# A change to a kernel

A Trainium2 kernel in raw Bass. Each change is traced through the code before it is run; then its result is given, and at the end why.

## The inputs

From the reference program:

~~~python
D_MODEL = 1024
BATCH = 1
SEQ = 512
DEPTH = 2
GRID_W = 64
CTX_LEN = 256
EPS = 1e-6
LN_EPS = 64e-5
MIX_W = D_MODEL
CHUNK = 128
A_GROUPS = 4
A_WIDTH = MIX_W // 2
A_GDIM = A_WIDTH // A_GROUPS
B_HEAD = 64
B_WIDTH = MIX_W // 2
B_HEADS = B_WIDTH // B_HEAD
DECAY_LORA = 64
AAA_LORA = 64
GATE_LORA = 128
C_WIDTH = MIX_W
C_HEADS = 4
C_HEAD = C_WIDTH // C_HEADS
QKV_BLOCK = 4
C_CHUNK = 128
D_FF = 2816
N_EVEN = (DEPTH + 1) // 2
N_ODD = DEPTH // 2
AB_IN = 2 * A_WIDTH + 3 * B_WIDTH + 2 * DECAY_LORA + 2 * AAA_LORA + GATE_LORA
C_IN = 2 * C_WIDTH + 4 * C_HEADS
_first_inputs = first_inputs
_narrow_inputs = first_inputs
DN_HEADS = 4
DN_DK = 128
DN_DV = 128
DN_QK = DN_HEADS * DN_DK
DN_V = DN_HEADS * DN_DV
DN_CONV = 5
CHUNK_2 = 64
N_DIR = 2
CF_WIDTH = 512
CF_CONV = 31
N_BRANCH = 2
D_IN = sum(SIZES)
_drawn_inputs = setup_inputs
def setup_inputs(seed=0):
    out = dict(first_inputs(seed))
    for name, value in second_inputs(seed + 1).items():
        if name != "x":
            out[name + "_2"] = value
    return out
def setup_inputs(seed=0):
    import zlib
    import numpy as np
    out = dict(_drawn_inputs(seed))
    spreads = {}
    factors = {'dn_norm_w_2': 3.445,
     'cf_conv_b_2': 8.0,
     'cf_ln_w_2': 5.789,
     'cf_ln_b_2': 8.0,
     'gate_b_2': 8.0}
    for name, (base, spread) in spreads.items():
        noise = np.random.default_rng([zlib.crc32(name.encode()), seed]).standard_normal(out[name].shape)
        drawn = base * np.exp(spread * noise) if base else spread * noise
        out[name] = __import__('jax').numpy.asarray(drawn.astype(out[name].dtype))
    for name, factor in factors.items():
        out[name] = (out[name] * factor).astype(out[name].dtype)
    return out
~~~

## The kernel

This version passes the check below. Parts that the changes do not touch are left out, as marked.

~~~python
from contextlib import ExitStack, contextmanager
import math
import concourse.bass as bass
from concourse import mybir
F32 = mybir.dt.float32
F32R = mybir.dt.float32r
U32 = mybir.dt.uint32
ALU = mybir.AluOpType
ACT = mybir.ActivationFunctionType
AX = mybir.AxisListType.X
P = 128
D = 1024
KD = D // P
CTX, LAT = 256, 512
T = CTX + LAT
# ... lines 16 to 19 left out
RC = 64
# ... lines 21 to 35 left out
def rwkv_constants():
# ... lines 37 to 39 left out
    before = [s < t, s > t]
    incl = [s <= t, s >= t]
    parts = [before[0], incl[0], before[1], incl[1]]
    both = lambda a: np.where(np.arange(P)[:, None] < RC, a[0], a[1])
    parts.append(both(before))
    for lv in range(5):
        w = 1 << lv
        parts.append(both([before[1], before[0]]) & (s // (2 * w) == t // (2 * w)) & (s // w != t // w))
    for d in range(2):
        parts.append(before[d] & (s // 32 != t // 32))
    pos = np.arange(T)[None, :] % RC
    parts.append(np.broadcast_to(pos != 0, (P, T)))
    return np.concatenate([np.asarray(x, np.float32) for x in parts], 1)
def delta_constants():
# ... lines 54 to 57 left out
    for d in range(2):
        incl = (s <= t) if d == 0 else (s >= t)
        parts.append(incl)
    for d in range(2):
        incl = (s <= t) if d == 0 else (s >= t)
        parts.append(np.where(incl, 0.0, NEG))
    near = 32 * (s // 32) + np.arange(32)[None, :]
    for d in range(2):
        strict = (near < s) if d == 0 else (near > s)
        for lv in range(5):
            w = 1 << lv
            parts.append(strict & (near // (2 * w) == s // (2 * w)) & (near // w != s // w))
    parts.append(near == s)
    parts.append(s // 4 == t // 4)
# ... lines 72 to 82 left out
        self.sem = sem
# ... lines 84 to 86 left out
        if who.turn is None or self not in who.per:
            return k
        return who.turn * who.per[self] + k
    def skip(self, who, n):
        self.seen[who.name] = self.seen.get(who.name, 0) + n
# ... lines 92 to 97 left out
    def wait_ge(self, sig, n=1):
        self.e.wait_ge(sig.sem, sig.due(self, n))
# ... lines 100 to 117 left out
def build(nc, A, out, ctx):
    SIGNALS.clear()
    V, S, G, M = nc.vector, nc.scalar, nc.gpsimd, nc.tensor
    def signal(name):
        q = Signal(ctx.enter_context(nc.semaphore(name)))
        q.label = name
        SIGNALS.append(q)
        return q
    def sb(name, n):
        return ctx.enter_context(nc.sbuf_tensor(name, [P, n], F32))
    def parts_at(name, n, before=0):
# ... lines 129 to 137 left out
    for i in range(SLOTS):
        ring_low.append(parts_at(f"ring_low{i}", 8 * P))
        ring.append(sb(f"ring{i}", 8 * P))
# ... lines 141 to 145 left out
    xT = x_all[:, :].rearrange("p (k t) -> p k t", k=KD)
    hT = h_all[:, :].rearrange("p (k t) -> p k t", k=KD)
    hlT = h_low[:, :].rearrange("p (k t) -> p k t", k=KD)
    ones, ident, halves, ident64 = gen[:, 0:P], gen[:, P:2 * P], gen[:, 2 * P:3 * P], gen[:, 3 * P:3 * P + 64]
    ARENA = (nc.sbuf_bytes_remaining - 512) // 4
# ... lines 151 to 180 left out
    cc_low = x_low[:, :].rearrange("p (k t) -> p k t", k=KD)[:, :, 0:CTX].rearrange("p (i a) t -> p i a t", a=2)
    arena = sb("arena", ARENA)
    banks = ctx.enter_context(nc.psum_tensor("bank", [P, 8 * 512], F32))
    psum = [banks[:, 512 * i:512 * i + 512] for i in range(8)]
    class Room:
        def __init__(self, at=0, end=ARENA, where=arena):
            self.at, self.end, self.where = at, end, where
        def take(self, n):
            self.at += n
            assert self.at <= self.end, (self.at, self.end)
            return self.where[:, self.at - n:self.at]
    def cols(name, at=0, n=1):
        return vec[:, COL[name] + at:COL[name] + at + n]
    BOTH = [(0, CTX), (CTX, LAT)]
    LATENT = [(CTX, LAT)]
    def bank_of(pair, seg):
        return psum[2 * pair + (seg[0] == 0)][:, 0:seg[1]]
    landed = [signal(f"block_landed{i}") for i in range(SLOTS)]
    item_done = signal("block_used")
    tile_read = signal("tile_read")
    inputs_in = signal("inputs_in")
    extra_in = signal("extra_in")
    phase_done = signal("phase_done")
    sq_ready = signal("squares_ready")
    sum_ready = signal("sums_ready")
# ... lines 206 to 212 stand in the diff
    pool_step = signal("pool_step")
    block_seen = signal("block_seen")
    split_ready = signal("split_ready")
    made = signal("dve_made")
    made_act = signal("act_made")
    prod = signal("product_ready")
    prod_act = signal("product_ready_act")
    to_act = signal("dve_to_act")
    to_dve = signal("act_to_dve")
    room_dve = signal("room_from_dve")
    room_pe = signal("banks_free")
    group_read = signal("group_read")
    bonus_read = signal("bonus_read")
    def link(e, step, ins):
        ins.then_inc(step.sem, 1)
        e.wait_ge(step)
    def loaded(e, n):
        e.e.wait_ge(extra_in.sem, 16 * n)
    def phase(e):
        if e.name != "sp":
            e.e.drain().then_inc(phase_done.sem, 1)
        e.wait_ge(phase_done, 4)
    def weights_sp(sp, w, n, start=0):
        def one(src, slot):
            sp.wait_ge(item_done)
            sp.e.dma_start(ring[slot][:, :], src).then_inc(landed[slot].sem, 16)
        n -= start
        turns = n // SLOTS if n >= 2 * SLOTS else 0
        if turns:
            with sp.repeat(turns, {item_done: SLOTS}) as i:
                for j in range(SLOTS):
                    one(w[bass.ds(i * SLOTS + (j + start), 1)].rearrange("a p n -> (a p) n"), (sp.items + j) % SLOTS)
        for j in range(turns * SLOTS, n):
            one(w[start + j], (sp.items + j) % SLOTS)
        sp.items += n
    def split_pool(pool, n, high, start, early=0, early_parts=0):
        pool.items = start
        for i in range(SLOTS):
            landed[i].seen["pool"] = 16 * ((start - i + SLOTS - 1) // SLOTS)
        def one(j):
            slot = (start + j) % SLOTS
            w, wh = ring[slot][:, :], high[slot]
            pool.wait_ge(landed[slot], 16)
            pool.e.sem_inc(block_seen.sem, 1)
            link(pool, pool_step, G.tensor_scalar(wh, w, 1.0, 0.0, ALU.mult, ALU.add))
            G.tensor_tensor(ring_low[slot][:, :], w, wh.bitcast(F32), ALU.subtract).then_inc(split_ready.sem, 1)
        if early:
            pool.wait_ge(split_go)
            for j in range(SLOTS):
                if j == early:
                    pool.e.wait_ge(h_ready.sem, early_parts + KD)
                one(j)
            n -= SLOTS
        turns = n // SLOTS
        with pool.repeat(turns, {pool_step: SLOTS, **{landed[i]: 16 for i in range(SLOTS)}}):
            for j in range(SLOTS):
                one(j)
        for j in range(turns * SLOTS, n):
            one(j)
    def split_product_pe(pe, n, high, xh, xl, segs, between=None, lead=None):
        def one(tile, slot, j=0):
            pe.wait_ge(tile_read)
            pe.wait_ge(split_ready)
            landed[slot].skip(pe, 16)
            wl, wh = ring_low[slot], high[slot]
# ... lines 278 to 296 left out
    def first_two_pe(pe, high, xh, xl):
        for seg in reversed(BOTH):
# ... lines 299 to 339 left out
    block_starts = {}
    def product_pe(pe, n, rhs, segs, parts=(8,), loop=True, last_part=None):
# ... lines 342 to 378 left out
        act.tiles += n
    norm_cols, spare = small[:, 64:70], small[:, 80:81]
    RT = banks[:, 3328:4096]
    y_squared, y_summed, y_scaled = signal("y_squared"), signal("y_squares_summed"), signal("y_scaled")
    x_squared, cols_ready, rt_spread = signal("x_squared"), signal("norm_columns_ready"), signal("norm_spread")
    part_made, part_split = signal("operand_part_made"), signal("operand_part_high_ready")
    h_ready, split_go = signal("operand_parts_ready"), signal("split_may_begin")
    def extent(segs):
        return segs[0][0], segs[-1][0] + segs[-1][1]
    def token_sums_pe(pe, k, n, t, segs):
        lo, hi = extent(segs)
        for c in range(lo // P, hi // P):
            ins = M.matmul(psum[4][:, n * c + k:n * c + k + 1], t[:, P * c:P * c + P], ones[:, 0:1], start=True, stop=True)
        if k == n - 1:
            ins.then_inc(sum_ready.sem, 1)
    def norm_spread_pe(pe, segs):
        lo, hi = extent(segs)
        pe.wait_ge(cols_ready)
# ... lines 397 to 402 stand in the diff
        pe.wait_ge(y_squared, KD)
        token_sums_pe(pe, 1, 2, sq(KD - 1), segs)
    def x_sum_pe(pe, k, segs):
        pe.wait_ge(x_squared)
        token_sums_pe(pe, k, KD, hT[:, k, :], segs)
    x_row_banks = lambda seg: psum[4][0:1, 256:256 + seg[1]] if seg[0] == 0 else psum[5][0:1, 0:seg[1]]
    x_row = hT[0:1, 0, :]
    row_ready = signal("norm_row_ready")
    def x_norm_pe(pe, segs):
        lo, hi = extent(segs)
        for k in range(KD):
            pe.wait_ge(x_squared)
            for seg in segs:
                ins = M.matmul(x_row_banks(seg), ones[:, 0:1], hT[:, k, seg[0]:seg[0] + seg[1]], start=k == 0, stop=k == KD - 1)
        ins.then_inc(sum_ready.sem, 1)
        pe.wait_ge(row_ready)
        for c in range(lo // P, hi // P):
            ins = M.matmul(psum[4][:, c:c + 1], x_row[:, P * c:P * c + P], ones[0:1, 0:1], start=True, stop=True)
        ins.then_inc(sum_ready.sem, 1)
        norm_spread_pe(pe, segs)
    def norm_root_act(act, segs):
        lo, hi = extent(segs)
        S.activation(spare, ones[:, 0:1], ACT.Sqrt)
        act.wait_ge(ms_ready)
# ... lines 427 to 435 stand in the diff
        if between:
            between()
        norm_root_act(act, segs)
    def x_row_dve(dve, segs):
        dve.wait_ge(sum_ready)
        for seg in segs:
            ins = V.tensor_copy(x_row[:, seg[0]:seg[0] + seg[1]], x_row_banks(seg))
        ins.then_inc(row_ready.sem, 1)
    def norm_roots_dve(dve, segs, n):
        lo, hi = extent(segs)
        a, b = lo // P, hi // P
        t = norm_cols[:, a:b]
        dve.wait_ge(sum_ready)
        sums = psum[4][:, n * a:n * b]
        if n > 1:
            link(dve, dve_step, V.tensor_reduce(t, sums.rearrange("p (c k) -> p c k", k=n), AX, ALU.add))
            sums = t
        V.tensor_scalar(t, sums, 1.0 / D, EPS, ALU.mult, ALU.add).then_inc(ms_ready.sem, 1)
        dve.wait_ge(root_ready)
# ... lines 455 to 462 stand in the diff
            if k:
                dve.wait_ge(y_scaled)
                V.tensor_tensor(xT[:, k - 1, lo:hi], xT[:, k - 1, lo:hi], y(k - 1)[:, lo:hi], ALU.add)\
                    .then_inc(to_act.sem, 1)
    def prenorm_split_dve(dve, segs, high):
        lo, hi = extent(segs)
        x_row_dve(dve, segs)
        norm_roots_dve(dve, segs, 1)
        for at, n in reversed(segs):
            tokens = slice(at, at + n)
            for k in range(KD + 1):
                if k < KD:
                    V.tensor_tensor(hT[:, k, tokens], xT[:, k, tokens], RT[:, tokens], ALU.mult).then_inc(scaled.sem, 1)
                if k:
                    dve.wait_ge(to_dve)
                    V.tensor_tensor(hlT[:, k - 1, tokens], hT[:, k - 1, tokens], high[:, k - 1, tokens].bitcast(F32),
                                    ALU.subtract).then_inc(h_ready.sem, 1)
    def prenorm_split_act(act, order, which, high):
        for seg in order:
            at = slice(seg[0], seg[0] + seg[1])
            for k in range(KD):
                act.wait_ge(scaled)
                for out in (high, hT):
                    ins = S.activation(out[:, k, at], hT[:, k, at], ACT.Identity, bias=mod_col(which + 1, k, seg),
# ... lines 487 to 502 left out
    def ada_rows(n):
        return ada_keep_rows if n else arena[:, 0:512]
    def ada_group(pe, g):
        n = ada_set(g)
        lo, hi = ADA_SETS[n]
# ... lines 508 to 524 left out
        lo, hi = ADA_SETS[n]
# ... lines 526 to 531 left out
    def first_norm_pe(pe):
        pe.wait_ge(ada_clear, 2)
        for g in range(ADA_FIRST):
            if g == 2:
                pe.wait_ge(y_summed)
                sq_ready.skip(pe, KD)
                token_sums_pe(pe, 0, 1, hT[:, 0, :], BOTH)
# ... lines 539 to 542 left out
    def first_norm_act(act):
        for k in range(KD):
            S.activation(hT[:, k, :], xT[:, k, :], ACT.Square).then_inc(sq_ready.sem, 1)
        norm_root_act(act, BOTH)
        ada_keep(act, 0)
        act.wait_ge(to_act)
        prenorm_split_act(act, BOTH, 0, hh_ab)
    def first_norm_dve(dve):
        dve.wait_ge(sq_ready)
        for k in range(1, KD):
            dve.wait_ge(sq_ready)
            ins = V.tensor_tensor(hT[:, 0, :], hT[:, 0, :], hT[:, k, :], ALU.add)
# ... lines 555 to 558 left out
        for at, n in BOTH:
            for k in range(KD):
                V.tensor_tensor(hT[:, k, at:at + n], xT[:, k, at:at + n], RT[:, at:at + n], ALU.mult).then_inc(scaled.sem, 1)
        ada_dve(dve, psum[3], 0, 4 * ADA_FIRST)
        modv_first_dve().then_inc(to_act.sem, 1)
        for at, n in BOTH:
            for k in range(KD):
                dve.wait_ge(to_dve)
                V.tensor_tensor(hlT[:, k, at:at + n], hT[:, k, at:at + n], hh_ab[:, k, at:at + n].bitcast(F32),
# ... lines 568 to 653 left out
    ada_first_slot = ada_slot[2:4] + [arena[:, 512 + 1024 * i:1536 + 1024 * i] for i in range(8)] + \
                     [arena[:, 4 * J4 + 1024 * i:4 * J4 + 1024 * i + 1024] for i in range(6)]
    def raw_seg(p, seg, tap):
        at = (0 if seg[0] == 0 else CTX + 1) + tap
# ... lines 658 to 727 left out
    def mixer_ab_in_act(act):
# ... lines 729 to 759 left out
        for i in range(12):
# ... lines 761 to 770 left out
            if 0 <= j < 4:
                if j >= 2:
                    act.wait_ge(kk_summed)
                S.activation(bprod[j % 2], kT[:, j, :], ACT.Square, scale=cols("b_kk", j)).then_inc(kk_squared.sem, 1)
# ... lines 775 to 779 left out
    def mixer_ab_in_dve(dve):
        for p in range(2):
            for at in (0, CTX + 1, T + 2):
# ... lines 783 to 832 left out
            link(dve, group_read, ins)
            link(dve, dve_step, V.tensor_tensor(uT[:, g, :], uT[:, g, :], vz, ALU.mult))
    LORA = [(0, 1, j) for j in range(4)] + [(1, 0, j) for j in range(4)] + [(1, 1, j) for j in range(4)] + \
           [(2, 0, j) for j in range(4)]
    NCH = T // RC
    HALF = (slice(0, 64), slice(64, 128))
    VTOK = [ring[n // 4][:, 256 * (n % 4):256 * (n % 4) + 256].rearrange("p (j v) -> p j v", j=4) for n in range(NCH)]
    values_turned, bonus_made, bonus_summed = signal("values_turned"), signal("bonus_made"), signal("bonus_summed")
    bonus_added = signal("bonus_added")
    def lora_pe(pe):
        def spread_kk(j):
            if j == 0:
                pe.wait_ge(cols_ready)
            else:
                pe.wait_ge(kk_read)
            for c in range(6):
                for h in range(2):
                    at = 12 * j + 2 * c + h
# ... lines 851 to 856 stand in the diff
            if pair >= 2:
                pe.wait_ge(room_pe)
            for n in (2 * pair, 2 * pair + 1):
                for j in range(4):
                    for h in HALF:
                        at = 256 * (n % 2) + 64 * j
                        ins = M.matmul(psum[6 + pair % 2][h, at:at + 64], vT[h, j, n * RC:(n + 1) * RC], ident64[h],
                                       start=True, stop=True)
            ins.then_inc(values_turned.sem, 1)
        for kind, d, j in LORA:
            rows = lora_rows(kind, d)
            pe.wait_ge(tile_read)
            for seg in BOTH:
                ins = M.matmul(bank_of(pe.tiles % 2, seg), loraw[rows, 512 * kind + P * j:512 * kind + P * j + P],
                               lora[rows, kind, seg[0]:seg[0] + seg[1]], start=True, stop=True)
            ins.then_inc(prod_act.sem, 1)
            pe.tiles += 1
        for j in range(4):
# ... lines 875 to 901 left out
    def lora_dve(dve):
        link(dve, dve_step, V.tensor_scalar(small[:, 48:52], cols("b_ka", 0, 4), -1.0, 1.0, ALU.mult, ALU.add))
        for j in range(4):
            dve.wait_ge(rt_spread)
# ... lines 906 to 962 left out
    def four(bank, at=0):
# ... lines 964 to 1270 left out
    def rwkv_pool(pool):
        for i in range(NCH):
            for s in range(2):
                if i:
                    pool.wait_ge(p_done, 1 if s else 9)
                G.tensor_copy(X[:, 2 * s:2 * s + 2].rearrange("p j h t -> p (j h) t"),
# ... lines 1277 to 1316 left out
    def ab_out_act(act):
        first, keep_tile = block_starts["ab_out"], keep_squared(yT_l0, sq_l0, BOTH, 2)
# ... lines 1319 to 1324 left out
    def ab_out_dve(dve):
        first, total = block_starts["ab_out"], sq_l0(0)
        for n in range(KD):
            if n + 2 < KD:
                split_low_dve(dve, first + n + 2, wh_a)
            if 1 <= n < KD - 1:
                dve.wait_ge(y_squared, 2 if n == 1 else 1)
                ins = V.tensor_tensor(total, total, sq_l0(n), ALU.add)
# ... lines 1333 to 1337 left out
    def rwkv_out_dve(dve):
# ... lines 1339 to 1342 left out
        spread = lambda a: ystat[:, a:a + 48].unsqueeze(2).to_broadcast([P, 48, RC])
        link(dve, dve_step, V.tensor_tensor(y, y, spread(0), ALU.subtract))
# ... lines 1345 to 1349 left out
        V.tensor_tensor(y, y, spread(48), ALU.mult).then_inc(made.sem, 1)
# ... lines 1351 to 1369 left out
    yT_l0 = lambda k: (rT, vT)[k // 4][:, k % 4, :]
    sq_l0 = lambda k: GT[k // 4][:, k % 4, :]
    def keep(dst, segs, func=ACT.Identity):
# ... lines 1373 to 1377 left out
    def keep_squared(dst, sq, segs, which):
        def evict(i, p):
            for seg in segs:
                ins = S.activation(sq(i)[:, seg[0]:seg[0] + seg[1]], bank_of(p, seg), ACT.Square)
# ... lines 1382 to 1390 left out
    line = [froom.take(CTX + 2) for _ in range(2)]
# ... lines 1392 to 1404 left out
    def hf_high(k):
        for where, n in ((hf_parts[0], 5), (hf_parts[1], 6), (hlT, 4), (hh_ffn, 4), (x_low[:, :].rearrange("p (k t) -> p k t", k=KD), 4)):
            if k < n:
                return where[:, 2 * k:2 * k + 2, 0:CTX]
            k -= n
    two = lambda t: t.rearrange("p (a t) -> p a t", a=2)
    def latent_down_pe(pe):
        block_starts["down", 1] = pe.items
        split_parts_pe(pe, KD, wh_ffn, lambda k, seg: (hf_high(k), hf_part(k)[:, CTX:T]), LATENT, DOWN, h_ready)
    def hf_high_act(act, t):
        act.wait_ge(part_made)
        S.activation(hf_high(t), two(hf[:, t, CTX:T]), ACT.Identity).then_inc(part_split.sem, 1)
    def hf_low_dve(dve, t):
        dve.wait_ge(part_split)
        V.tensor_tensor(two(hf_part(t)[:, CTX:T]), two(hf[:, t, CTX:T]), hf_high(t).bitcast(F32), ALU.subtract)\
            .then_inc(h_ready.sem, 1)
    def latent_down_act(act):
        first, keep_tile = block_starts["down", 1], keep_squared(lambda k: hT[:, k, :], lambda k: fsq[:, k, :], LATENT, 5)
# ... lines 1423 to 1426 left out
            act.wait_ge(item_done, 3)
            keep_tile(n, act.tiles % 2).then_inc(tile_read.sem, 1)
            act.tiles += 1
            if n < KD - 1:
                split_high_act(act, first + 3 * n + 5, wh_ffn)
    def latent_down_dve(dve):
        first, total = block_starts["down", 1], fsq[:, 0, CTX:T]
        for n in range(KD):
            for b in range(2):
                if n < KD - 1:
                    split_low_dve(dve, first + 3 * n + 3 + b, wh_ffn)
            if 1 <= n < KD - 1:
                dve.wait_ge(y_squared, 2 if n == 1 else 1)
                ins = V.tensor_tensor(total, total, fsq[:, n, CTX:T], ALU.add)
                if n < KD - 2:
                    link(dve, dve_step, ins)
                else:
                    ins.then_inc(y_summed.sem, 1)
# ... lines 1445 to 1451 stand in the diff
    def f_high_of(k):
        return f_high[0][:, k - 8, :] if k < 16 else f_high[1][:, k - 16, :]
    DOWN_ORDER = [(0, 0), (1, 0), (0, 1), (0, 2), (1, 1), (1, 2)] + [(n, b) for n in range(2, KD) for b in range(3)]
    def full_down_pe(pe):
        block_starts["down", 0] = pe.items
        pe.e.wait_ge(pair_free.sem, 2 + 8)
        for n, b in DOWN_ORDER:
            slot = pe.items % SLOTS
            if b == 0:
                pe.wait_ge(tile_read)
                pe.wait_ge(landed[slot], 16)
            else:
                pe.wait_ge(split_ready)
                landed[slot].skip(pe, 16)
            for q in range(DOWN[b]):
                k, at = 8 * b + q, slice(q * P, q * P + P)
                if b and n == 0:
                    pe.wait_ge(h_ready)
# ... lines 1470 to 1484 left out
    def full_down_act(act):
        first, keep_tile = block_starts["down", 0], keep_squared(lambda k: hT[:, k, :], down_sq, BOTH, 5)
        parts = [i for i, (n, b) in enumerate(DOWN_ORDER) if b]
        def split(i):
            if parts[i] != 2 and parts[i] - 1 not in parts:
                landed[(first + parts[i] - 1) % SLOTS].skip(act, 16)
            split_high_act(act, first + parts[i], wh_ffn)
        for k in range(8, 16):
            f_high_act(act, k)
        blocks_from(act, first)
        for i in range(2):
            landed[(first + i) % SLOTS].skip(act, 16)
            split(i)
        act.wait_ge(pair_free, 2)
        for k in range(16, KF):
            f_high_act(act, k)
        for n in range(KD):
            if n < KD - 1:
# ... lines 1503 to 1514 stand in the diff
            dve.wait_ge(part_split)
            V.tensor_tensor(hf_part(k), hf[:, k, :], f_high_of(k).bitcast(F32), ALU.subtract).then_inc(h_ready.sem, 1)
        parts = [i for i, (n, b) in enumerate(DOWN_ORDER) if b]
        for k in range(8, 16):
            if k in (9, 11):
                split_low_dve(dve, first + parts[(k - 9) // 2], wh_ffn)
            low(k)
        for k in range(16, KF):
            low(k)
        for n in range(KD):
            if n < KD - 1:
# ... lines 1526 to 1532 stand in the diff
        y_squared.skip(dve, 1)
    def grid_at(q, dy, dx):
        return grid[q][:, dy:dy + ROWS, dx:dx + COLS]
    def ffn_act(act, layer, segs):
        lo, hi = segs[0][0], segs[-1][0] + segs[-1][1]
        with act.repeat(KF // 2, {item_done: 4, conv_ready: 2, pair_free: 2}) as t:
            for q in range(2):
                act.wait_ge(item_done)
                act.wait_ge(pair_free)
                par = (act.tiles + 2 * q) % 2
                for seg in segs:
                    if seg[0]:
                        ins = S.activation(grid_at(q, 1, 1), bank_of(par, seg).rearrange("p (r c) -> p r c", c=COLS),
                                           ACT.Identity)
                    else:
                        ins = S.activation(line[q][:, 1:1 + CTX], bank_of(par, seg), ACT.Identity)
                ins.then_inc(tile_read.sem, 1)
# ... lines 1550 to 1558 left out
    def ffn_dve(dve, layer, segs):
# ... lines 1560 to 1562 left out
        dve.e.sem_inc(pair_free.sem, 2)
        lo, hi = segs[0][0], segs[-1][0] + segs[-1][1]
        taps = [(dy, dx) for dy in (1, 0, 2) for dx in (0, 1, 2)]
        with dve.repeat(KF // 2, {tile_read: 4, dve_step: 18, gelu_ready: 2}) as t:
            for q in range(2):
                w = lambda dy, dx: vec[:, bass.ds(t * 2 + (COL["ffn_conv"] + KF * (9 * layer + 3 * dy + dx) + q), 1)]
                dve.wait_ge(tile_read, 2)
                for n, (dy, dx) in enumerate(taps):
                    for seg in segs:
# ... lines 1572 to 1574 left out
                        elif dy == 1:
                            a = line[q][:, dx:dx + CTX]
# ... lines 1577 to 1589 left out
                dve.e.sem_inc(pair_free.sem, 1)
# ... lines 1591 to 1593 left out
    grid_room = lambda q: conv[q][:, CTX:T].rearrange("p (r c) -> p r c", c=COLS)
    A_BANK, B_BANK = (psum[6], psum[7]), (psum[4], psum[5])
    def latent_up_pe(pe):
        def product(bank, slot, lead=None):
# ... lines 1598 to 1600 left out
            for k in range(KD):
# ... lines 1602 to 1604 left out
                xh, xl = hh_ffn[:, k, CTX:T], hlT[:, k, CTX:T]
# ... lines 1606 to 1631 left out
    def latent_up_act(act, first):
        act.wait_ge(grid_clear)
        for t in range(KF):
# ... lines 1635 to 1647 left out
            S.activation(conv[q][:, CTX:T], conv[q][:, CTX:T], ACT.Gelu_apprx_tanh,
# ... lines 1649 to 1654 left out
    def latent_up_dve(dve, first):
# ... lines 1656 to 1661 left out
        def gate(t):
            dve.wait_ge(gelu_done)
            dve.wait_ge(item_done, 2)
            V.tensor_tensor(hf[:, t, CTX:T], conv[t % 2][:, CTX:T], B_BANK[t % 2], ALU.mult).then_inc(pair_done.sem, 1)
            dve.wait_ge(pair_done)
            dve.e.sem_inc(part_made.sem, 1)
# ... lines 1668 to 1722 left out
    states = [arena[:, KD * LAT:KD * LAT + 8 * VONE].rearrange("p (h a v) -> p a h v", h=4, a=2), vtk[:, 0:2]]
    assert 8 * VONE <= KD * (T - LAT) + CTX
    def state(d, h):
        return states[d][:, :, h, :]
    def first_state(h):
        return xT[:, 2 * h:2 * h + 2, 0:256]
# ... lines 1729 to 1736 left out
        for n, segs in ((7, BOTH), (8, LATENT)):
# ... lines 1738 to 1747 left out
    def mlstm_in_act(act):
# ... lines 1749 to 1753 left out
        for k in range(KD):
            act.wait_ge(to_act)
# ... lines 1756 to 1767 left out
        act.wait_ge(to_act)
# ... lines 1769 to 1771 left out
        act.wait_ge(to_act)
# ... lines 1773 to 1787 left out
    def mlstm_in_dve(dve):
        for k in range(KD):
            dve.wait_ge(tile_read)
            shift3_dve(dve, xmT[:, k, :], xcT[:, k, :], lambda tap: cols("c_conv", 8 * tap + k), BOTH, dve_step)\
                .then_inc(to_act.sem, 1)
        gate_rows_dve(dve)
        tile_read.skip(dve, 8)
    def gate_rows_dve(dve):
# ... lines 1796 to 1798 left out
        V.tensor_copy(RX[r, :], RX[64:128, :]).then_inc(to_act.sem, 1)
# ... lines 1800 to 1803 left out
        V.tensor_scalar(RW[r, :], RW[r, :], 1.0, None, ALU.add).then_inc(to_act.sem, 1)
# ... lines 1805 to 1837 left out
        V.tensor_tensor(chunks(RK), chunks(RA), per(6), ALU.subtract).then_inc(to_act.sem, 1)
    def mlstm_mid_pe(pe):
        block_starts["qkv"] = tile_read.seen["pe"]
        for n in range(KD):
# ... lines 1842 to 1853 left out
            for m in range(2):
                ins = M.matmul(psum[2 * p + m][:, :], w[:, P * m:P * m + P], xcT[:, n, CTX:T], start=True, stop=True)
# ... lines 1856 to 1860 left out
    def mlstm_mid_act(act):
        for n in range(KD):
# ... lines 1863 to 1876 left out
            if n == 1:
                r = slice(0, 64)
                act.wait_ge(to_act)
# ... lines 1880 to 1886 left out
    def qstage(n):
        return arena[:, n * LAT:n * LAT + LAT]
    def mlstm_mid_dve(dve):
# ... lines 1890 to 1892 left out
        V.tensor_copy(ctk.rearrange("p c q d h -> p (c q d h)"), psum[6][:, 0:192]).then_inc(to_act.sem, 1)
        tile_read.skip(dve, 23)
    weights_made = signal("qkv_weights_made")
    def mlstm_weights_pool(pool):
        loaded(pool, 9)
        for n in range(KD):
            if n >= 2:
                pool.e.wait_ge(tile_read.sem, block_starts["qkv"] + 3 * n - 1)
            for a in range(3):
                ins = G.tensor_tensor(bdm[n % 2][:, P * a:P * a + P].rearrange("p (g o) -> p g o", o=4),
# ... lines 1903 to 1953 left out
    def head_squares_act(u):
        i, d, h = UNITS[u]
        c = mchunk(d, i) - 2
        return S.activation(sq_scratch[u % 2], hacc[:, c, 256 * h:256 * h + 256], ACT.Square,
                            accum_out=mstat[:, 4 * c + h:4 * c + h + 1])
    def mlstm_scan_act(act):
        def keys_and_weights(u):
# ... lines 1961 to 1967 left out
            if c >= 2:
                act.wait_ge(to_act)
# ... lines 1970 to 1991 left out
        act.wait_ge(to_act)
# ... lines 1993 to 1999 left out
    def mlstm_scan_dve(dve):
# ... lines 2001 to 2019 left out
        def distances(u):
            i, d, h = UNITS[u]
            if mchunk(d, i) >= 2:
                dve.wait_ge(prod)
                V.tensor_tensor(tb[u % 2], ROWS_IN[u % 2][:, P:2 * P], neg128[d], ALU.subtract).then_inc(to_act.sem, 1)
# ... lines 2025 to 2036 left out
        def divisor(u):
            i, d, h = UNITS[u]
            c, den, total = mchunk(d, i), dens[u % 2], t1b[u % 2][:, 256:257]
# ... lines 2040 to 2042 left out
            link(dve, dve_step, V.tensor_scalar(den[:, 0:1], total, -1.0, ctk[:, c, 2, d, h:h + 1], ALU.mult, ALU.max))
            link(dve, dve_step, V.tensor_tensor(den[:, 0:1], den[:, 0:1], total, ALU.max))
# ... lines 2045 to 2079 left out
    def c_out_dve(dve):
        first, total = block_starts["c_out"], ysq1[:, 0, CTX:T]
        for n in range(KD):
            if n + 2 < KD:
                split_low_dve(dve, first + n + 2, wh_c)
            if 1 <= n < KD - 1:
                dve.wait_ge(y_squared, 2 if n == 1 else 1)
                ins = V.tensor_tensor(total, total, ysq1[:, n, CTX:T], ALU.add)
# ... lines 2088 to 2102 left out
    def mlstm_out_act(act):
# ... lines 2104 to 2108 left out
        for n in range(KD):
            S.activation(xcT[:, n, CTX:T], xcT[:, n, CTX:T], ACT.Identity, scale=cols("c_skip", n))\
# ... lines 2111 to 2113 left out
    def mlstm_out_dve(dve):
# ... lines 2115 to 2123 left out
        for n in range(KD):
            dve.wait_ge(prod)
            dve.wait_ge(to_dve)
            t = xcT[:, n, CTX:T]
# ... lines 2128 to 2168 left out
    ccT = xT[:, :, 0:CTX].rearrange("p (i a) t -> p i a t", a=2)
# ... lines 2170 to 2197 left out
    def delta_split_act(act, ready, high):
        for k in range(KD):
            if ready:
                act.wait_ge(to_act)
            S.activation(high[:, k, :], hT[:, k, CTX:T], ACT.Identity).then_inc(to_dve.sem, 1)
    def delta_split_dve(dve, high, low):
        for k in range(KD):
            dve.wait_ge(to_dve)
            ins = V.tensor_tensor(low(k), hT[:, k, CTX:T], high[:, k, :].bitcast(F32), ALU.subtract)
# ... lines 2207 to 2225 left out
    def delta_in_pe(pe, l):
        block_starts["delta", l] = pe.items
        def ab_strips():
            loaded(pe, 12 + 2 * l)
            for k in range(KD):
                j = k % 4
                ins = M.matmul(psum[6][32 * j:32 * j + 32, :], wab[:, k, :], hT[:, k, CTX:T], start=k < 4, stop=k >= 4)
# ... lines 2233 to 2272 left out
        for i in range(24):
            split_product_pe(pe, 1, wh_d, part(hh_d, CTX), part(hl_d, CTX), LATENT, lead=None if i else h_ready)
# ... lines 2275 to 2290 left out
    def delta_in_act(act, l):
# ... lines 2292 to 2305 left out
        for i in range(24):
# ... lines 2307 to 2327 left out
            if 3 <= i <= 14:
# ... lines 2329 to 2333 left out
                else:
# ... lines 2335 to 2337 left out
                    S.activation(sqb[j % 2], qkvT[:, j, :], ACT.Square).then_inc(sq_ready.sem, 1)
# ... lines 2339 to 2353 left out
    def delta_prenorm_dve(dve, l):
# ... lines 2355 to 2357 left out
        for k in range(KD + 1):
            if k < KD:
                V.scalar_tensor_tensor(hT[:, k, CTX:T], xT[:, k, CTX:T], cols("norm_w", 8 * l + k), RT[:, CTX:T],
                                       ALU.mult, ALU.mult).then_inc(to_act.sem, 1)
            if k:
                dve.wait_ge(to_dve)
                V.tensor_tensor(hl_d[:, k - 1, :], hT[:, k - 1, CTX:T], hh_d[:, k - 1, :].bitcast(F32), ALU.subtract)                    .then_inc(h_ready.sem, 1)
# ... lines 2365 to 2760 left out
    def branch_pe(pe, l):
# ... lines 2762 to 2774 left out
        for i in range(20):
            split_product_pe(pe, 1, wh_b, part(hh_b, CTX), part(hlT), LATENT, lead=None if i else h_ready)
# ... lines 2777 to 2788 left out
    def branch_act(act, l):
# ... lines 2790 to 2796 left out
        for i in range(20):
# ... lines 2798 to 2809 left out
            if i == CC + 3:
                act.wait_ge(cc_centered)
                S.activation(cfsq.rearrange("p i (a t) -> p i a t", a=2), ccT, ACT.Square).then_inc(cc_sq.sem, 1)
# ... lines 2813 to 2828 left out
    def branch_dve(dve, l):
        first = block_starts["branch", l]
        mean = drt[:, 0:LAT]
        spread = halves2(mean).unsqueeze(1).to_broadcast([P, 4, 2, CTX])
# ... lines 2833 to 2836 left out
        for k in range(KD):
            dve.wait_ge(to_dve)
            V.tensor_tensor(hlT[:, k, CTX:T], hT[:, k, CTX:T], hh_b[:, k, :].bitcast(F32), ALU.subtract)\
# ... lines 2840 to 2844 left out
        for i in range(20):
            split_low_dve(dve, first + i + 2, wh_b)
            at = CONV_IN + CONV_POST * i
            if at < 124:
                conv_taps(dve, l, at, min(CONV_POST, 124 - at))
                if at + CONV_POST >= 124:
                    dve.wait_ge(conv_step)
                    dve.e.sem_inc(cc_ready.sem, 1)
# ... lines 2853 to 2866 left out
            if i == CC + 3:
                dve.wait_ge(cc_summed)
                link(dve, dve_step, V.tensor_scalar(mean, psum[1][:, :], 1.0 / 512, None, ALU.mult))
                V.tensor_tensor(ccT, ccT, spread, ALU.subtract).then_inc(cc_centered.sem, 1)
# ... lines 2871 to 2873 left out
            if i == CC + 6:
                dve.wait_ge(root_ready)
                link(dve, dve_step, V.reciprocal(mean, mean))
                V.tensor_tensor(ccT, ccT, spread, ALU.mult).then_inc(cc_scaled.sem, 1)
# ... lines 2878 to 2895 left out
    def join_pe(pe):
        blocks_before.append(pe.items)
# ... lines 2898 to 2946 left out
    def join_dve(dve, l):
# ... lines 2948 to 2964 left out
        for n in range(KD):
# ... lines 2966 to 2968 left out
            link(dve, joined, V.tensor_tensor(xT[:, n, CTX:T], xT[:, n, CTX:T], psum[n % 2][:, :], ALU.add))
            dve.e.sem_inc(to_act.sem, 1)
    def tile_ready(dve):
        dve.wait_ge(item_done)
    def final_dve(dve):
        norm_roots_dve(dve, LATENT, KD)
        for k in range(KD):
            V.scalar_tensor_tensor(hT[:, k, CTX:T], xT[:, k, CTX:T], cols("final_w", k), RT[:, CTX:T],
# ... lines 2977 to 2979 left out
    def _(e):
        sp = Engine("sp", e)
        e.dma_start(vec[:, :], A["vectors"]).then_inc(inputs_in.sem, 16)
        e.dma_start(gen[:, :], A["gen_consts"]).then_inc(inputs_in.sem, 16)
        e.dma_start(xT, A["x_in"]).then_inc(inputs_in.sem, 16)
        ada_first_sp(sp, 0, 12)
        weights_sp(sp, A["ab_v"], 1)
        ada_first_sp(sp, 12, 14)
        weights_sp(sp, A["ab_v"], 2, start=1)
        ada_first_sp(sp, 14, 16)
        weights_sp(sp, A["ab_v"], 4, start=2)
        ada_used.skip(sp, 4 * ADA_FIRST)
        ada_sp(sp, ADA_FIRST, ADA_FIRST + 1)
        mixer_ab_load_sp(sp)
        ada_sp(sp, ADA_FIRST + 1, ADA_TILES - 1)
        weights_sp(sp, A["ab_in"], 1)
        ada_sp(sp, ADA_TILES - 1, ADA_TILES)
        weights_sp(sp, A["ab_in"], 2, start=1)
        for j in range(2, 19):
            ada_sp(sp, ADA_TILES - 2 + j, min(ADA_TILES - 1 + j, ADA_GROUPS))
            weights_sp(sp, A["ab_in"], j + 1, start=j)
# ... lines 3001 to 3007 stand in the diff
        weights_sp(sp, A["c_in"], SLOTS)
        phase(sp)
        phase(sp)
        mlstm_load_sp(sp)
        weights_sp(sp, A["c_in"], 17, start=SLOTS)
        weights_sp(sp, A["c_out"], 8)
        weights_sp(sp, A["ffn_up1"], 2 * KF)
        weights_sp(sp, A["ffn_down1"], 24)
        for l in range(2):
            weights_sp(sp, A[f"d_branch{l}"], 2)
            weights_sp(sp, A[f"d_in{l}"], 2)
            for _ in range(1 if l else 3):
                phase(sp)
            delta_load_sp(sp, l)
            weights_sp(sp, A[f"d_in{l}"], 12, start=2)
            weights_sp(sp, A[f"d_branch{l}"], 8, start=2)
            weights_sp(sp, A[f"d_in{l}"], 16, start=12)
            weights_sp(sp, A[f"d_branch{l}"], 28, start=8)
# ... lines 3026 to 3028 left out
        for k in range(KD):
            sp.wait_ge(final_ready)
            e.dma_start(out[:, k, :], hT[:, k, CTX:T]).then_inc(stored.sem, 16)
        sp.wait_ge(stored, 16 * KD)
    @block.tensor
    def _(e):
        pe = Engine("pe", e)
        e.sem_inc(item_done.sem, SLOTS)
        pe.wait_ge(inputs_in, 48)
        pe.wait_ge(made_act)
        first_norm_pe(pe)
        mixer_ab_in_pe(pe)
        phase(pe)
        lora_pe(pe)
        phase(pe)
        rwkv_pe(pe)
        phase(pe)
        rwkv_out_pe(pe)
        ab_out_pe(pe)
# ... lines 3048 to 3059 stand in the diff
        mlstm_scan_pe(pe)
        phase(pe)
        mlstm_out_pe(pe)
        c_out_pe(pe)
        y_sums_pe(pe, lambda k: ysq1[:, k, :], LATENT)
        phase(pe)
        norm_spread_pe(pe, LATENT)
        x_norm_pe(pe, LATENT)
        e.sem_inc(a_read.sem, 2)
        e.sem_inc(pair_done.sem, 2)
        block_starts["ffn", 1] = pe.items
        latent_up_pe(pe)
        latent_down_pe(pe)
        y_sums_pe(pe, lambda k: fsq[:, k, :], LATENT)
        phase(pe)
        norm_spread_pe(pe, LATENT)
        x_norm_pe(pe, LATENT)
# ... lines 3077 to 3081 left out
            join_pe(pe)
    @block.scalar
    def _(e):
        act = Engine("act", e)
        e.sem_inc(tile_read.sem, 2)
        item_done.skip(act, SLOTS)
        act.wait_ge(inputs_in, 48)
        act.wait_ge(ada_clear)
        S.activation(ada_cols[:, :, 30:32], cols("c", 0, 16).rearrange("p (s k) -> p k s", s=2), ACT.Silu)\
            .then_inc(made_act.sem, 1)
        first_norm_act(act)
        mixer_ab_in_act(act)
        phase(act)
        lora_act(act)
        phase(act)
        rwkv_act(act)
        phase(act)
        rwkv_out_act(act)
# ... lines 3100 to 3111 stand in the diff
        mlstm_mid_act(act)
        mlstm_scan_act(act)
        phase(act)
        mlstm_out_act(act)
        c_out_act(act)
        phase(act)
        def first_blocks():
            blocks_from(act, block_starts["ffn", 1])
            for i in range(2):
                split_high_act(act, block_starts["ffn", 1] + i, wh_ffn)
        norm_root_act(act, LATENT)
        x_norm_act(act, LATENT, first_blocks)
        prenorm_split_act(act, LATENT, 3, hh_ffn)
        latent_up_act(act, block_starts["ffn", 1])
        latent_down_act(act)
        phase(act)
        norm_root_act(act, LATENT)
        for k in range(KD):
# ... lines 3130 to 3139 left out
            join_act(act, l)
        norm_root_act(act, LATENT)
    @block.vector
    def _(e):
        dve = Engine("dve", e)
        tile_read.skip(dve, 2)
        V.memset(ada_cols, 0.0).then_inc(ada_clear.sem, 1)
        dve.wait_ge(inputs_in, 48)
        V.tensor_reduce(row_sum, ident.rearrange("p (j c) -> p c j", j=4), AX, ALU.add).then_inc(ada_clear.sem, 1)
        first_norm_dve(dve)
        mixer_ab_in_dve(dve)
        ada_dve(dve, psum[7], 4 * ADA_FIRST, 96)
        modv_dve(dve, 0)
        phase(dve)
        lora_dve(dve)
        phase(dve)
        rwkv_dve(dve)
        phase(dve)
# ... lines 3158 to 3164 stand in the diff
        prenorm_split_dve(dve, BOTH, hh_ffn)
        ffn_dve(dve, 0, BOTH)
        full_down_dve(dve)
        tile_read.skip(dve, 8)
        phase(dve)
        add_normed_dve(dve, BOTH, lambda k: hT[:, k, :])
        dve.e.sem_inc(split_go.sem, 1)
        modv_dve(dve, 1)
        prenorm_split_dve(dve, BOTH, hh_m)
        mlstm_in_dve(dve)
        mlstm_mid_dve(dve)
        mlstm_scan_dve(dve)
        phase(dve)
        mlstm_out_dve(dve)
        c_out_dve(dve)
        tile_read.skip(dve, 8)
        phase(dve)
        add_normed_dve(dve, LATENT, lambda k: xmT[:, k, :])
# ... lines 3183 to 3188 left out
        phase(dve)
        add_normed_dve(dve, LATENT, lambda k: hT[:, k, :])
        for l in range(2):
            split_low_dve(dve, block_starts["delta", l], wh_d)
            delta_prenorm_dve(dve, l)
            delta_in_dve(dve, l)
            phase(dve)
            delta_scan_dve(dve)
            branch_dve(dve, l)
            join_dve(dve, l)
        final_dve(dve)
    @block.gpsimd
    def _(e):
        pool = Engine("pool", e)
        def phases(n):
            for _ in range(n):
                phase(pool)
        split_pool(pool, 23, wh_ab, block_starts["ab"])
# ... lines 3207 to 3214 stand in the diff
        phases(1)
        phases(2)
def tiles_of(w, n=P):
    import numpy as np
    k, m = w.shape
    return np.ascontiguousarray(w.reshape(k // P, P, m // n, n).transpose(2, 1, 0, 3)).reshape(m // n, P, -1)
def lay_out(I):
    import numpy as np
    r = lambda a: np.asarray(a).reshape(-1, P)
    rows = {"c": np.concatenate([r(I["c"]), r(I["c_ctx"])]), "ada_b": r(I["ada_b"]), "mix_pre": r(I["norm_mix_pre"]),
            "mix_post": r(I["norm_mix_post"]), "ffn_pre": r(I["norm_ffn_pre"]), "ffn_post": r(I["norm_ffn_post"]),
            "ffn_conv": r(I["ffn_conv"]), "ffn_conv_b": r(I["ffn_conv_b"]), "norm_w": r(I["norm_w_2"]),
            "qkv_conv": r(I["qkv_conv_w_2"]), "dn_norm": r(I["dn_norm_w_2"]), "cf_conv": r(I["cf_conv_w_2"]),
            "cf_conv_b": r(I["cf_conv_b_2"]), "cf_ln_w": r(I["cf_ln_w_2"]), "cf_ln_b": r(I["cf_ln_b_2"]),
            "gate_b": r(I["gate_b_2"]), "final_w": r(I["final_norm_w_2"])}
    for name, _ in VECTORS:
        if name not in rows:
            rows[name] = r(I[name])
# ... lines 3233 to 3235 left out
    L["x_in"] = np.ascontiguousarray(x.reshape(KD, P, T).transpose(1, 0, 2))
# ... lines 3237 to 3263 left out
        both = np.concatenate([I["w_dn_out_2"][l], I["w_cf_out_2"][l]])
# ... lines 3265 to 3284 left out
    arrays, A = {}, {}
# ... lines 3286 to 3288 left out
        A[name] = nc.dram_tensor(f"in_{name}_dram", a.shape, mybir.dt.from_np(a.dtype), kind="ExternalInput").ap()
# ... lines 3290 to 3294 left out
~~~

## The check

Each version is built for the chip and then run in the instruction-level simulator with its race detector on. The run must end, and the outputs must be finite and agree with the reference within bounds. A version can fail by a data race, a semaphore race, a deadlock, NaN or inf, wrong values, a read of memory that it has not written, or a refusal by the build. The simulator fills memory that was never written with NaN and refuses most reads of bytes that still belong to an earlier tile.

## Change 1, to the kernel above

~~~diff
--- before.py
+++ after.py
@@ -206,7 +206,6 @@
     ms_ready = signal("mean_squares_ready")
     root_ready = signal("roots_ready")
     scaled = signal("scaled_ready")
-    moved = signal("inputs_moved")
     dve_step = signal("dve_step")
     act_step = signal("act_step")
     stored = signal("stored")
@@ -397,6 +396,18 @@
         for c in range(lo // P, hi // P):
             ins = M.matmul(RT[:, P * c:P * c + P], norm_cols[:, c:c + 1].to_broadcast([P, P]), ident, start=True, stop=True)
         ins.then_inc(rt_spread.sem, 1)
+        spreads.append(segs)
+    spreads, rt_context = [], arena[:, 27000:27000 + CTX]
+    context_scale, added = signal("context_scale_ready"), signal("squares_or_added")
+    def context_scale_act(act, nth):
+        act.e.wait_ge(rt_spread.sem, nth)
+        S.activation(rt_context, RT[:, 0:CTX], ACT.Identity).then_inc(context_scale.sem, 1)
+    def add_normed_pool(pool, y):
+        pool.wait_ge(context_scale)
+        for k in range(KD):
+            t, x = y(k)[:, 0:CTX], xT[:, k, 0:CTX]
+            link(pool, pool_step, G.tensor_tensor(t, t, rt_context, ALU.mult))
+            G.tensor_tensor(x, x, t, ALU.add).then_inc(added.sem, 1)
     def y_sums_pe(pe, sq, segs):
         pe.wait_ge(y_summed)
         token_sums_pe(pe, 0, 2, sq(0), segs)
@@ -427,9 +438,10 @@
         t = norm_cols[:, lo // P:hi // P]
         S.activation(t, t, ACT.Sqrt).then_inc(root_ready.sem, 1)
     def x_square_act(act, k, segs):
-        lo, hi = extent(segs)
-        act.wait_ge(to_act)
-        S.activation(hT[:, k, lo:hi], xT[:, k, lo:hi], ACT.Square).then_inc(x_squared.sem, 1)
+        for lo, n in reversed(segs):
+            act.wait_ge(to_act if lo else added)
+            ins = S.activation(hT[:, k, lo:lo + n], xT[:, k, lo:lo + n], ACT.Square)
+        ins.then_inc(x_squared.sem, 1)
     def x_norm_act(act, segs, between=None):
         for k in range(KD):
             x_square_act(act, k, segs)
@@ -455,8 +467,8 @@
         V.reciprocal(t, t).then_inc(cols_ready.sem, 1)
         dve.wait_ge(rt_spread)
     def add_normed_dve(dve, segs, y):
-        lo, hi = extent(segs)
         norm_roots_dve(dve, segs, 2)
+        lo, hi = CTX, T
         for k in range(KD + 1):
             if k < KD:
                 V.tensor_tensor(y(k)[:, lo:hi], y(k)[:, lo:hi], RT[:, lo:hi], ALU.mult).then_inc(y_scaled.sem, 1)
@@ -851,6 +863,7 @@
                     ins = M.matmul(KK_RT[HALF[h], P * c:P * c + P], kk_cols[:, at:at + 1].to_broadcast([P, 64]), ident,
                                    start=True, stop=True)
             ins.then_inc(rt_spread.sem, 1)
+            spreads.append(BOTH)
         for pair in range(6):
             if 1 <= pair <= 4:
                 spread_kk(pair - 1)
@@ -1445,7 +1458,6 @@
             if n < KD - 1:
                 split_low_dve(dve, first + 3 * n + 5, wh_ffn)
         y_squared.skip(dve, 1)
-    y_added = signal("y_squares_added")
     down_sq_at = (27952, 32816, 32816 + T)
     assert FLAT8 + A8 <= WH_FFN and DEEP6 + 6 * T <= FLAT8 and 27952 + T <= WH_FFN and 32816 + 2 * T <= ARENA
     down_sq = lambda k: arena[:, down_sq_at[0 if k == 0 else 1 + k % 2]:down_sq_at[0 if k == 0 else 1 + k % 2] + T]
@@ -1503,12 +1515,12 @@
                 split(2 * n + 2)
             act.wait_ge(item_done, 4 if n == 0 else 2 if n == 1 else 3)
             if n >= 3:
-                act.wait_ge(y_added)
+                act.wait_ge(added)
             keep_tile(n, act.tiles % 2).then_inc(tile_read.sem, 1)
             act.tiles += 1
             if n < KD - 1:
                 split(2 * n + 3)
-        y_added.skip(act, 1)
+        added.skip(act, 1)
     def full_down_dve(dve):
         first, total = block_starts["down", 0], down_sq(0)
         def low(k):
@@ -1526,7 +1538,7 @@
                 split_low_dve(dve, first + parts[2 * n + 2], wh_ffn)
             if 1 <= n < KD - 1:
                 dve.wait_ge(y_squared, 2 if n == 1 else 1)
-                link(dve, y_added, V.tensor_tensor(total, total, down_sq(n), ALU.add))
+                link(dve, added, V.tensor_tensor(total, total, down_sq(n), ALU.add))
             if n < KD - 1:
                 split_low_dve(dve, first + parts[2 * n + 3], wh_ffn)
         dve.e.sem_inc(y_summed.sem, 1)
@@ -3001,7 +3013,7 @@
         for _ in range(3):
             phase(sp)
         weights_sp(sp, A["ab_out"], SLOTS)
-        e.dma_start(xT, A["x_in"]).then_inc(moved.sem, 16)
+        e.dma_start(xT, A["x_in"]).then_inc(inputs_in.sem, 16)
         weights_sp(sp, A["ab_out"], 8, start=SLOTS)
         weights_sp(sp, A["ffn_up0"], 2 * KF)
         weights_sp(sp, A["ffn_down0"], 24)
@@ -3048,12 +3060,14 @@
         y_sums_pe(pe, sq_l0, BOTH)
         phase(pe)
         norm_spread_pe(pe, BOTH)
+        block_starts["y spread", 0] = len(spreads)
         x_norm_pe(pe, BOTH)
         ffn_pe(pe, 0, BOTH)
         full_down_pe(pe)
         y_sums_pe(pe, down_sq, BOTH)
         phase(pe)
         norm_spread_pe(pe, BOTH)
+        block_starts["y spread", 1] = len(spreads)
         x_norm_pe(pe, BOTH)
         mlstm_in_pe(pe)
         mlstm_mid_pe(pe)
@@ -3100,12 +3114,14 @@
         ab_out_act(act)
         phase(act)
         norm_root_act(act, BOTH)
+        context_scale_act(act, block_starts["y spread", 0])
         x_norm_act(act, BOTH)
         prenorm_split_act(act, BOTH[::-1], 3, hh_ffn)
         ffn_act(act, 0, BOTH)
         full_down_act(act)
         phase(act)
         norm_root_act(act, BOTH)
+        context_scale_act(act, block_starts["y spread", 1])
         x_norm_act(act, BOTH)
         prenorm_split_act(act, BOTH[::-1], 0, hh_m)
         mlstm_in_act(act)
@@ -3158,7 +3174,7 @@
         rwkv_out_dve(dve)
         ab_out_dve(dve)
         tile_read.skip(dve, 8)
-        dve.wait_ge(moved, 16)
+        dve.wait_ge(inputs_in, 16)
         phase(dve)
         add_normed_dve(dve, BOTH, yT_l0)
         dve.e.sem_inc(split_go.sem, 1)
@@ -3207,8 +3223,10 @@
         phases(2)
         rwkv_pool(pool)
         phases(2)
+        add_normed_pool(pool, yT_l0)
         split_pool(pool, 2 * KF, wh_ffn, block_starts["ffn", 0], early=2, early_parts=block_starts["ffn parts"])
         phases(1)
+        add_normed_pool(pool, lambda k: hT[:, k, :])
         split_pool(pool, 17, wh_m, block_starts["mlstm"], early=2, early_parts=block_starts["mlstm parts"])
         mlstm_weights_pool(pool)
         phases(2)
~~~

### Trace

1. The hunks in order.
- `moved` is removed.
- After `norm_spread_pe`: a list `spreads`, `rt_context` at arena columns 27000 to 27256, and signals `context_scale` and `added`. `context_scale_act` copies PSUM `RT[:, 0:256]` to SBUF; `add_normed_pool` scales and adds the context columns on GpSimd.
- `x_square_act` goes per segment, latent on `to_act`, context on `added`.
- `add_normed_dve` keeps only columns 256 to 768.
- `spread_kk` appends to `spreads`.
- `y_added` is removed; `full_down_act` and `full_down_dve` use `added`.
- The second `x_in` load increments `inputs_in`; DVE waits `inputs_in, 16`.
- PE records `len(spreads)` after two spreads; ACT calls `context_scale_act` twice; Pool calls `add_normed_pool` twice.

2. Names and semaphore budget. `spreads` is a closure name bound in `build` before any engine body runs. Two signals go and two come, so the number of semaphores is unchanged. PE's body is emitted before ACT's, so `block_starts["y spread", 0]` exists when ACT uses it.

3. Does `nth` name the right spread? Among the printed increments of `rt_spread`, each is followed by an append: one in `norm_spread_pe`, one in `spread_kk`. With one first norm, four kk spreads and the y norm, nth is 6; DVE's printed relative waits agree (first norm, four in `lora_dve`, then `norm_roots_dve`). The x norm makes 7 and the next y norm 8. The call inside `first_norm_pe` is left out, but any call through the helper is counted. PE alone increments it in program order.

4. PSUM banks. `RT = banks[:, 3328:4096]`: columns 0 to 255 of RT lie in bank 6 (3328 to 3583), 256 to 767 fill bank 7. ACT reads bank 6, DVE now reads only bank 7, so the two readers cannot collide; the Trainium skill's PSUM page counts even read against read in one bank and quadrant as a collision. PE meanwhile writes banks 4 and 5 in `x_norm_pe`. Its next spread into banks 6 and 7 follows eight `x_squared` waits; ACT's copy precedes those squares, and DVE's last RT read precedes the `to_act` they waited for. Closed. GpSimd sees only `rt_context`, `y` and `xT`, all SBUF.

5. Which phase does Pool stand in? PE passes phase 1 after mixer in, 2 after lora, 3 after rwkv, 4 after `y_sums_pe(pe, sq_l0, BOTH)`. Pool has `phases(2)`, `rwkv_pool`, `phases(2)`, so the first add follows phase 4. The ffn split and `phases(1)` put the second add after phase 5, when ACT's `hT` tiles are complete.

6. The xT reload. SP issues it after its third phase, when PE, ACT and DVE have long passed `wait_ge(inputs_in, 48)` to reach phase 1, so the fourth DMA cannot meet those waits. DVE's relative wait is 48 + 16 = 64, the full completion count of four DMAs, before its drain in phase 4. Pool's reads of `xT` follow phase 4. Closed.

7. One add by hand. Pool waits `context_scale`. k=0: t = t * rt_context, linked on `pool_step`; then x = x + t increments `added` to 1. k=7 ends at 8. ACT for k: latent waits `to_act`, context waits `added` k+1, then `ins.then_inc(x_squared.sem, 1)` on the context square. The latent square was issued earlier on ACT's strict FIFO, and PE reads both after the increment. In the second add `y(k)` is `hT[:, k]`, which ACT's square overwrites: Pool's read of t ended before `added`, DVE's before `to_act`. DVE's later read of context `xT` in `prenorm_split_dve` follows `sum_ready`, which follows all squares. No cycle: Pool needs only ACT's copy, which needs PE's spread, which needs `cols_ready`, which needs `root_ready`, issued by ACT beforehand.

8. The shared `added` count on ACT. First add: 8 waits, seen 8. `full_down_act`: n=3..7 waits 9..13, then skip 1, seen 14. DVE makes six adds, values 9 to 14. At n=3 ACT waits 9, the add of n=1, which frees `down_sq(1)`, the buffer n=3 overwrites; at n=7 it waits 13, the add of n=5. The second Pool add makes 15 to 22 and ACT waits for exactly those. Increments of Pool and DVE are separated: DVE's begin after ACT consumed 8, and Pool's second eight after phase 5.

9. The same count on DVE. Question: does `link(dve, added, ...)` still wait for its own add? `skip` keeps `seen[who.name]` per engine, and DVE has never waited on `added` nor skipped 8. So it waits 1 to 6 while the semaphore already holds 8: every one of these waits passes at once. The add on `total` may therefore be pending when DVE goes on. That is a real loss of six fences.

10. Does anything else order add n before add n+1? `parts` is [2, 3, 4, 5, 7, 8, 10, 11, ...]. At n=1 DVE issues the add, then `split_low_dve` for `parts[5]` = 8, block (2,2). Add n=2 waits for `y_squared` of tile 2; ACT writes it after `item_done` reaches the blocks of tile 2, and PE multiplies (2,2) only after `split_ready` for it, raised by that split, which sits behind add n=1 in DVE's strict FIFO. So add n=1 has finished. The rule holds for each n: the tail split is (n+1,2), and tile n+1 needs it. This leans on a later completion covering earlier ones of one engine; `x_row_dve` relies on it too, raising `row_ready` only on its last copy.

11. The last add, n=6. `dve.e.sem_inc(y_summed.sem, 1)` is a sequencer instruction, and the Trainium skill's PSUM page warns that such an increment does not mark completion. With the link passing early, `y_summed` may come before the add ends. Yet PE, before `y_sums_pe`, has waited `split_ready` for (7,2), whose split is issued after add n=6. PE's read of `down_sq(0)` is thus behind the add. The weakened wait turns out to cost nothing.

12. Is 27000 to 27256 free? `down_sq(0)` begins at 27952, and `27952 + T <= WH_FFN` puts `wh_ffn` at 28720 or above, so neither touches it. Older accesses are drained at the phases, and Pool's last read ends before ACT's eighth `added`, hence before prenorm writes of ACT and DVE. Pool's own split comes after its adds. Only `yT_l0` (`rT`, `vT`) or lasting data could overlap; their placement is left out.

13. `pool_step` grows by 16 over two adds, all waited by Pool itself through `link`, so its base for later `repeat` loops agrees with the count. LATENT calls: `reversed(LATENT)` is (256, 512), waits `to_act` only, matching DVE.

14. Weighing. The riskiest change is the shared `added`, whose DVE waits are already met; `split_low_dve(dve, first + parts[2 * n + 3], wh_ffn)` closes it through PE and ACT. What remains is the unseen placement at 27000 and how strictly the detector views that chain. The forecast is a pass.

Verdict before the run: it passes the check (chance of passing: 75 in 100).

### Result

The version passed the check. It also gave the right result on a Trainium2 chip.

## Why change 1 passed

A near version failed with a data race:

~~~text
PsumBankConflict: PSUM bank conflict (core 0): PE WRITE(bank) and the earlier Activation READ(bank) both use PSUM bank 6, partitions 0-31, and nothing orders them: the earlier instruction is Activation instruction #586 and engine PE is only synchronized with Activation instructions through #585.
Prior Instruction I-21033 : ACT Activation wait:S[norm_spread]>=2 out=[dt.float32@arena_set+27000:[[34512, 128], [1, 256]]] in=[dt.float32@bank_set+3328:[[4096, 128], [1, 256]], 0, 1, 0] func=ActivationFunctionType.Identity  update:S[context_scale_ready]++1
[cut]
~~~

From that version to this one (the hunks that bear on the fault; 8 others are left out):

~~~diff
--- before.py
+++ after.py
@@ -862,4 +864,5 @@
                                    start=True, stop=True)
             ins.then_inc(rt_spread.sem, 1)
+            spreads.append(BOTH)
         for pair in range(6):
             if 1 <= pair <= 4:
~~~

The easiest place to break is the absolute wait `act.e.wait_ge(rt_spread.sem, nth)` before ACT copies `RT[:, 0:CTX]` from bank 6. `nth` is `len(spreads)`, so every increment of `rt_spread` needs its append. `spread_kk` increments the same semaphore four times, for j = 0 to 3. With `spreads.append(BOTH)` there, the first call gets 1 + 4 + 1 = 6 and the second 8.

The near version lacks that append. Its message shows the result: `S[norm_spread]>=2`, the first norm plus the y norm, with the four kk spreads uncounted. The first norm and the first kk spread already make 2, so the wait was met long before the y norm's spread.

ACT instruction #586 could then read bank 6 before PE wrote it. PE was synchronized only through #585, likely the `Sqrt` that raises `root_ready`, since PE's spread waits `cols_ready`, which DVE raises after `root_ready`. The PE instruction is cut from the message; it is likely the y norm's matmul into `RT`.

The deciding rule, from the message, is that two engines on one PSUM bank and partitions must be ordered; the Trainium skill's PSUM page states the same by bank and quadrant. At 6, the read follows that spread's last matmul, and PE's next spread waits for eight `x_squared` that come after the copy.

The trace in hindsight. Step 3 decided it: it counted the four kk spreads and got 6, then 8. The near version's 2 fits that recount, and shows that the first norm appends exactly once, which step 3 had to take from left-out lines of `first_norm_pe`. Step 4 closed the later bank 6 writes.



Step 14 ranked the shared `added` as riskiest, though the near version broke at the count of step 3. Steps 9 to 11 rest partly on the unprinted parts of `due` and `split_low_dve`; the pass fits them but does not prove them. Step 12 left open who else holds `rt_context`; the simulator found no fault there, and the chip run is separately reported right.

To carry over. When a new wait takes an absolute semaphore value from a build-time count, check that every place that increments that semaphore also adds to the count, including users in other parts of the kernel such as `spread_kk`.
